# A change to a kernel

A Trainium2 kernel in raw Bass. Each change is traced through the code before it is run; then its result is given, and at the end why.

## The inputs

From the reference program:

~~~python
D_MODEL = 1024
BATCH = 1
SEQ = 256
DEPTH = 2
A_HEADS = 4
A_KEY_DIM = 128
A_VAL_DIM = 128
A_KEY_WIDTH = A_HEADS * A_KEY_DIM
A_WIDTH = A_HEADS * A_VAL_DIM
HGRN_CHUNK = 64
B_WIDTH = D_MODEL - A_WIDTH
B_BLOCKS = 8
B_BLOCK_DIM = B_WIDTH // B_BLOCKS
B_CONV = 4
RG_C = 8.0
C_HEADS = 16
C_HEAD_DIM = D_MODEL // C_HEADS
Q_BLOCK = 128
D_FF = 2816
FFN_CONV = 3
EPS = 1e-6
N_EVEN = (DEPTH + 1) // 2
N_ODD = DEPTH // 2
EVEN_SIZES = (A_KEY_WIDTH, A_KEY_WIDTH, A_WIDTH, A_WIDTH, B_WIDTH, B_WIDTH)
EVEN_IN = sum(EVEN_SIZES)
ODD_SIZES = (D_MODEL, D_MODEL, D_MODEL, C_HEADS)
ODD_IN = sum(ODD_SIZES)
N_MIXERS = 2
N_EVEN_2 = (DEPTH + 1) // 2
N_ODD_2 = DEPTH // 2
MLA_HEADS = 16
QK_NOPE = 64
QK_ROPE = 32
V_DIM = 64
Q_LORA = 384
KV_LORA = 256
MLA_IN = Q_LORA + KV_LORA + QK_ROPE
ROPE_THETA = 10000.0
NEG_INF = -1e30
S5_GROUP = 16
S5_GROUPS = D_MODEL // S5_GROUP
S5_STATE = 64
DT_MIN = 0.001
DT_MAX = 0.1
N_EXPERTS = 8
TOP_K = 2
D_FF_EXPERT = 3584
def setup_inputs(seed=0):
    out = dict(first_inputs(seed))
    for name, value in second_inputs(seed + 1).items():
        if name != "x":
            out[name + "_2"] = value
    return out
def setup_inputs(seed=0):
    import zlib
    import numpy as np
    out = dict(_drawn_inputs(seed))
    spreads = {}
    factors = {'hgrn_lb_logits': 4.924,
     'rg_ba': 8.0,
     'rg_bx': 8.0,
     'ffn_conv_b': 3.364,
     'mix_norm_2': 2.893,
     'mla_q_norm_2': 8.0,
     'mla_kv_norm_2': 5.224,
     's5_lambda_re_2': 64.0,
     's5_lambda_im_2': 26.824,
     's5_log_dt_2': 39.2,
     's5_b_re_2': 59.384,
     's5_b_im_2': 50.248,
     's5_c_re_2': 29.936,
     's5_c_im_2': 51.24,
     'ffn_norm_2': 3.825}
    for name, (base, spread) in spreads.items():
        noise = np.random.default_rng([zlib.crc32(name.encode()), seed]).standard_normal(out[name].shape)
        drawn = base * np.exp(spread * noise) if base else spread * noise
        out[name] = __import__('jax').numpy.asarray(drawn.astype(out[name].dtype))
    for name, factor in factors.items():
        out[name] = (out[name] * factor).astype(out[name].dtype)
    return out
~~~

## The kernel

This version passes the check below. Parts that the changes do not touch are left out, as marked.

~~~python
from contextlib import ExitStack
import numpy as np
import concourse.bass as bass
from concourse import mybir
P = 128
T = 256
D = 1024
KD = D // P
HEADS = 16
HD = D // HEADS
ROPE = 32
EPS = 1e-6
# ... lines 13 to 20 left out
EXPERTS = 8
# ... lines 22 to 30 left out
UP, DOWN = 2 * D, D
RING = 4
PLACES = 2 * RING
# ... lines 34 to 41 stand in the diff
F32 = mybir.dt.float32
ALU = mybir.AluOpType
ACT = mybir.ActivationFunctionType
AX = mybir.AxisListType
TURN_A = 6.28125
TURN_B = float(np.float32(np.floor((2 * np.pi - TURN_A) * 2.0**21) / 2.0**21))
TURN_C = float(np.float32(2 * np.pi - TURN_A - TURN_B))
INV_TURN = float(np.float32(1 / (2 * np.pi)))
# ... lines 50 to 58 left out
def phase_units(name):
# ... lines 60 to 65 left out
    if name == "mla_uv":
        return [2 * D]
# ... lines 68 to 117 left out
CST = {}
_t = 0
for _name, _c in [("ident", P), ("mask", P), ("rot", P), ("chunk", T), ("time", T), ("iota8", 8), ("before", P), ("pair", PAIRS)]:
# ... lines 121 to 123 left out
class Order:
    def __init__(self, eng, sem):
        self.eng, self.sem, self.n = eng, sem, 0
    def mark(self, instruction):
        instruction.then_inc(self.sem, 1)
        self.n += 1
        return self.n
    def wait(self, n=None):
        self.eng.wait_ge(self.sem, self.n if n is None else n)
def build_program(nc, a):
    ctx = ExitStack()
    with ctx:
# ... lines 136 to 145 left out
        proj = sb("proj", [P, 20, T])
        vtok = sb("vtok", [P, 2, D])
# ... lines 148 to 157 left out
        stat = sb("stat", [P, HEADS, 9])
        tiny = sb("tiny", [P, 24, 8])
        idx = sb("idx", [P, 2, 8], mybir.dt.uint32)
# ... lines 161 to 167 stand in the diff
        rot = cst[:, CST["rot"]:CST["rot"] + P]
        chunk_mask = cst[:, CST["chunk"]:CST["chunk"] + T]
        time_row = cst[:, CST["time"]:CST["time"] + T]
        before = cst[:, CST["before"]:CST["before"] + P]
# ... lines 172 to 175 left out
        def part(start, tiles=1):
            return scr[:, start * T:(start + tiles) * T]
        ps = ctx.enter_context(nc.psum_tensor("ps", [P, 8, 512], F32))
# ... lines 179 to 196 left out
        def y_sum(d):
            return ps[:, d // 5, d % 5 * CAP:d % 5 * CAP + CAP]
        def pair(f, k):
            return ps[:, 4 + f % 2 * 2 + k, 0:T]
        def gate_up(f, k):
            return ps[:, 4 + f % 2, k * CAP:(k + 1) * CAP]
# ... lines 203 to 238 left out
        at = {n: sem("at_" + n) for n in (
# ... lines 240 to 248 left out
        combined, first_copied = sem("combined"), sem("first_copied")
        moe_loaded = [sem(f"moe_loaded{i}") for i in range(PLACES)]
        moe_free = sem("moe_free")
# ... lines 252 to 258 stand in the diff
        st = part(24, 6)
        vt = vtok[0:CHUNK].rearrange("p a (b n) -> p (a b) n", n=P)
        kt = yT[0:CHUNK].rearrange("p a (b n) -> p (a b) n", n=P)
        sc = proj[0:CHUNK, 4:8].rearrange("p a n -> p (a n)")
        xc = part(30, 4).rearrange("p (a n) -> p a n", a=4)
        rm = part(34, 4).rearrange("p (a n) -> p a n", a=4)
        ra, gr_, gi_ = proj[:, 8:12], mixT[:, 4:8], sq[:, 4:8]
        gbuf, vbuf, hid = ([part(4 * k + i) for i in range(4)] for k in range(3))
        gnorm, vnorm = ([part(24 + 2 * k + i) for i in range(2)] for k in range(2))
        UNITS = FF_TILES // FT_UNIT
        x_half = [[hT[:, 4 * i:4 * i + 4, g * P:(g + 1) * P] for i in range(2)] for g in range(2)]
        x_sum = [vtok[:, i // 2, i % 2 * 512:i % 2 * 512 + 512].rearrange("p (c n) -> p c n", c=4)
# ... lines 271 to 281 left out
        raw = [part(4 + 2 * k, 2).rearrange("p (f n) -> p f n", f=2) for k in range(2)]
        scaled2 = [part(24 + 2 * k, 2).rearrange("p (f n) -> p f n", f=2) for k in range(2)]
        acted2 = [part(2 * i, 2).rearrange("p (f n) -> p f n", f=2) for i in range(2)]
        hid2 = [part(8 + 2 * i, 2).rearrange("p (f n) -> p f n", f=2) for i in range(2)]
        def mid(k, n):
            return sq[:, 4 * k + n, 0:P]
        vals2 = part(28, 2).rearrange("p (f n) -> p f n", f=2)
# ... lines 289 to 295 left out
        mraw = part(0, 6).rearrange("p (a n) -> p a n", a=6)
        mnorm = part(6, 5).rearrange("p (a n) -> p a n", a=5)
        qpe_raw = part(12, 4).rearrange("p (a n) -> p a n", a=4)
        kpe, cos, sin, ang, turns, red, mag_ = (part(i) for i in (16, 17, 18, 19, 20, 21, 11))
        mask3 = part(22, 2)[:, 0:3 * P]
        posf = scr[0:1, 24 * T:25 * T]
        onesrow = scr[0:1, 25 * T:25 * T + P]
        tmp = part(30, 2).rearrange("p (a n) -> p a n", a=2)
        pbuf, pTs = ([scr[:, (at_ + 3 * i) * P:(at_ + 3 * i + 3) * P] for i in range(4)]
                     for at_ in (2 * 26, 2 * 32))
        halves = [part(i, 2).rearrange("p (a n) -> p a n", a=4)
                  for i in (*range(0, 12, 2), *range(20, 34, 2))]
        sv = halves[0]
        ss, scs, sA, sB, sC, sD = (halves[1 + 2 * i:3 + 2 * i] for i in range(6))
# ... lines 310 to 316 stand in the diff
        ysum = part(26, 3)[:, 0:KD * CAP].rearrange("p (a n) -> p a n", a=KD)
        posm = part(24)[:, 0:2 * 8].rearrange("p (g n) -> p g n", g=2)
        sel = part(25)[:, 0:2 * 8].rearrange("p (g n) -> p g n", g=2)
        mixd = [part(32)[:, 0:P], part(32)[:, P:2 * P]]
        s5p = part(34, 3).rearrange("p (a n) -> p a n", a=24)
        k0T = part(37).rearrange("p (q n) -> p q n", q=KD)
        abar = mixT[:].rearrange("p a n -> p (a n)").rearrange("p (r t c) -> p r t c", r=2, t=S5_TILES)
        aT = proj[:, 8:16].rearrange("p a n -> p (a n)").rearrange("p (r q n) -> p r q n", r=2, q=KD)
        caT = part(12, 8).rearrange("p (r q n) -> p r q n", r=2, q=KD)
        xin = yT[:].rearrange("p a n -> p (a n)").rearrange("p (g d) -> p g d", g=2)
        spare = [part(20, 4), part(28, 4)]
# ... lines 328 to 330 left out
        bT = vtok[:].rearrange("p r (q n) -> p r q n", n=P)
        cT = yT[:].rearrange("p a n -> p (a n)").rearrange("p (r q n) -> p r q n", r=2, q=KD)
        DT, LA, ANG, TRN, RED, MAG, SIN, ABS, COS, AR, AI, DEN, GR, GI, PHI, S1, AFULL, MAG2, PHI2 = range(19)
        (LMAX, LD0, LD1, LD2, LSUM, LREC, LB, OML, SPA, SPE, SPL, SPM, SP4, SP8, LG0, LG1, MX0, MX1,
         IX0, IX1, CB0, CB1, GA, GB) = range(24)
        scale_of = {"fox": 1.0, "mla": float(np.float32((HD + ROPE) ** -0.5))}
        at0 = {"fox": 0, "mla": HEADS}
        mix_at = {"fox": KD, "mla": 2 * KD}
        mix0 = {"even_out": 0, "odd_out": KD, "mla_o": 2 * KD}
        tile_slots = [(len(LOADED) - SLOTS + h // 2) % SLOTS for h in range(PLACES)]
# ... lines 341 to 353 stand in the diff
        def _(sp):
            for g in range(2):
                sp.dma_start(xin[:, g], a["x"][g]).then_inc(x_loaded[g], 16)
# ... lines 357 to 362 left out
            for name in STREAM:
                sizes, u0, w = phase_units(name), UNIT0[name], a["w_" + name]
                def load(u, unit, name=name, sizes=sizes, w=w, u0=u0):
                    sp.wait_ge(slot_free, unit + u0 + 1)
                    sp.dma_start(slots[(u0 + u) % SLOTS][:, 0:sizes[u]],
                                 w[bass.ds(unit, 1), :, 0:sizes[u]].rearrange("o p n -> p (o n)")
                                 ).then_inc(slot_loaded[(u0 + u) % SLOTS], 16)
                fours = len(sizes) // SLOTS if name in FFN and name != "ffn2" else 0
                if fours:
                    with sp.Fori(0, fours) as i:
                        for u in range(SLOTS):
                            load(u, i * SLOTS + u)
                for u in range(fours * SLOTS, len(sizes)):
                    if name == "even_in" and u == 0:
                        continue
                    load(u, u)
# ... lines 379 to 388 left out
            def load_tile(h, unit):
                sp.dma_start(places[h], a["w_moe"][bass.ds(unit, 1), :, :].rearrange(
# ... lines 391 to 394 left out
            for h in range(RING):
                sp.wait_ge(moe_free, RING + h + 1)
                load_tile(h, TILES - RING + h)
            with sp.Fori(2, TILES // RING - 1) as i:
                for h in range(RING):
                    sp.wait_ge(moe_free, i * RING + h + 1)
                    load_tile(RING + h, i * RING + h)
            for g in range(2):
                sp.wait_ge(out_taken, 2 * (g + 1))
                sp.dma_start(a["out"][g], proj[:, 0:8].rearrange("p a n -> p (a n)")[
                    :, g * D:(g + 1) * D]).then_inc(out_stored, 16)
            sp.wait_ge(out_stored, 32)
        @block.gpsimd
        def _(pool):
            pool.memset(ones[:, :], 1.0).then_inc(cleared, 1)
            pool.memset(xbp[:, :, 0:3], 0.0).then_inc(cleared, 1)
# ... lines 411 to 418 stand in the diff
            pool.wait_ge(hg["scopied"], 2)
            pool.affine_select(out=sc, in_=sc, pattern=[[0, 16], [1, CHUNK]], base=0,
                               channel_multiplier=-1, compare_op=ALU.is_ge, fill=0.0
                               ).then_inc(hg["masked"], 1)
            pool.wait_ge(mix_ready, KD)
# ... lines 424 to 445 stand in the diff
            for n in range(4):
                pool.indirect_dma_start(
                    out=returned[n], out_offset=None, in_=rows_out,
                    in_offset=bass.IndirectOffsetOnAxis(ap=back_row[:, n:n + 1], axis=0)
# ... lines 450 to 452 left out
        def _(act):
            own = Order(act, act_own)
            def squares(name, src, ready, first, at_=0):
                for c in range(dict(NORMS)[name]):
                    act.wait_ge(ready, first + c + 1)
                    act.activation(sq[:, at_ + c], src[:, c], ACT.Square).then_inc(sq_ready, 1)
# ... lines 459 to 560 left out
            def attention(kind):
                n0 = at0[kind]
                p0 = n0 // 2
                def exponents(h):
# ... lines 565 to 567 left out
                    act.activation(pbuf[h % 4][:, 0:P], ps[:, 4 + h % 4, 0:P], ACT.Exp,
                                   bias=stat[:, h, 3:4], scale=scale_of[kind],
                                   accum_out=stat[:, h, 5:6])
                    act.activation(pbuf[h % 4][:, P:3 * P], ps[:, 4 + h % 4, P:3 * P], ACT.Exp,
                                   bias=stat[:, h, 4:5], scale=scale_of[kind],
# ... lines 573 to 600 left out
            def take_values(n0, scale=None):
                for i in range(4):
                    act.wait_ge(at["vtile"], n0 + i + 1)
                    half, g = divmod(i, 2)
                    act.activation(vtok[:, g, half * 512:half * 512 + 512], ps[:, 2 * g + half, :],
                                   ACT.Copy, scale=1.0 if scale is None else scale[:, g:g + 1]
                                   ).then_inc(at["vtaken"], 1)
            def fox():
# ... lines 609 to 614 left out
                own.wait()
                own.mark(act.activation(fa, fa, ACT.Exp, scale=-1.0))
                own.wait()
# ... lines 618 to 683 left out
            def s5_parameters(k):
# ... lines 685 to 691 left out
                own.wait()
                act.activation(s5p[:, COS], s5p[:, ABS], ACT.Sin, scale=-1.0,
                               bias=float(np.pi / 2)).then_inc(s5["trig"], 1)
            def mla():
# ... lines 696 to 702 left out
                own.wait()
# ... lines 704 to 720 left out
            def s5_mixer():
# ... lines 722 to 729 left out
                def sincos(q):
# ... lines 731 to 734 left out
                    own.wait()
                    act.activation(scs[q % 2], scs[q % 2], ACT.Sin, scale=-TWO_PI_SAFE,
                                   bias=float(np.pi / 2)).then_inc(s5["sincos"], 1)
# ... lines 738 to 772 left out
            def take_tokens(half):
                act.wait_ge(mo["hturned"], half + 1)
                for g in range(2):
# ... lines 776 to 778 left out
                    if half == 0:
                        own.wait()
                        own.mark(act.activation(col[:, 26 + g:27 + g], col[:, 24 + g:25 + g], ACT.Copy,
                                                bias=EPS, scale=1.0 / D))
                    own.wait()
                if half:
                    for g in range(2):
                        act.activation(col[:, g:g + 1], col[:, 24 + g:25 + g], ACT.Sqrt,
                                       bias=col[:, 26 + g:27 + g], scale=1.0 / D).then_inc(rt["root"], 1)
# ... lines 788 to 797 left out
            def experts():
# ... lines 799 to 811 left out
                with act.Else():
                    experts_gathered()
                    act.activation(stat[:, 0, 0:1], ones[:, 0:1], ACT.Sqrt)
                    act.wait_ge(moe_free, RING + EXPERTS * FE_TILES)
# ... lines 816 to 818 left out
                    act.wait_ge(mo["ystored"], 16 * (EXPERTS - 1))
# ... lines 820 to 831 left out
            def final_norm():
                for g in range(2):
                    for half in range(2):
# ... lines 835 to 839 left out
                        own.wait()
# ... lines 841 to 843 left out
                    own.wait()
                    act.activation(col[:, 4 + g:5 + g], col[:, 25 + 2 * g:26 + 2 * g], ACT.Sqrt,
                                   bias=col[:, 28 + g:29 + g], scale=1.0 / D).then_inc(fin["root"], 1)
            act.wait_ge(cleared, 1)
            own.mark(act.activation(stat[:, 0, 0:1], ones[:, 0:1], ACT.Sqrt))
            for g in range(2):
# ... lines 850 to 852 left out
                own.wait()
                act.activation(col[:, g:g + 1], col[:, 24 + g:25 + g], ACT.Sqrt, bias=EPS,
                               scale=1.0 / D).then_inc(lead_act, 1)
# ... lines 856 to 860 left out
            own.wait()
            own.mark(act.activation(tiny[:, SPE, 0:4], tiny[:, SPA, 0:4], ACT.Exp, scale=-1.0))
            own.wait()
# ... lines 864 to 885 left out
        def _(pe):
# ... lines 887 to 920 left out
            def linear(phase, src, ready, first, some=None, ring=WORK, bank0=4):
                tiles, k = LINEAR[phase]
                per = UNIT_TILES if k == KD else tiles
                for i in some or range(tiles):
# ... lines 925 to 936 left out
                    if i % per == per - 1 or i == tiles - 1:
                        pe.wait_ge(tile_ready, n + 1)
                        pe.sem_inc(slot_free, 1)
# ... lines 940 to 950 left out
            def feed_forward(phase):
# ... lines 952 to 1000 left out
                pe.sem_inc(slot_free, 1)
            def dense_seven(phase):
# ... lines 1003 to 1071 left out
                pe.sem_inc(slot_free, 1)
            def hgrn_rglru():
                tiles = LINEAR["even_in"][0]
                def project(i):
# ... lines 1076 to 1089 left out
                    if i % UNIT_TILES == UNIT_TILES - 1 or i == tiles - 1:
                        pe.wait_ge(tile_ready, i + 1)
                        pe.sem_inc(slot_free, 1)
# ... lines 1093 to 1183 left out
            def attention(kind, products):
# ... lines 1185 to 1207 left out
                def output(p):
                    pe.wait_ge(at["eventaken"], p0 + p + 1)
                    pe.wait_ge(at["oddtaken"], p0 + p + 1)
                    if p >= 2:
                        pe.wait_ge(mix_ready, mix_at[kind] + p - 1)
# ... lines 1213 to 1219 left out
                pe.wait_ge(at["vtaken"], 4 if kind == "fox" else 8)
# ... lines 1221 to 1239 left out
            def values(phase, src, k, n0):
                units = len(phase_units(phase))
                for half in range(2):
# ... lines 1243 to 1251 left out
                    if units == 2 or half == 1:
                        pe.wait_ge(at["vtile"], n0 + 2 * half + 2)
                        pe.sem_inc(slot_free, 1)
# ... lines 1255 to 1315 left out
            def s5_mixer():
# ... lines 1317 to 1350 left out
                def glu(i, chunks):
# ... lines 1352 to 1363 left out
                    if chunks[-1] == KD - 1:
                        m.then_inc(tile_ready, 1)
                        if i % UNIT_TILES == UNIT_TILES - 1 or i == 2 * KD - 1:
                            pe.wait_ge(tile_ready, n + 1)
                            pe.sem_inc(slot_free, 1)
                pe.wait_ge(s5["bbar"], 2)
                for n in range(16):
                    r, q = divmod(n, 8)
                    m = pe.transpose(ps[:, 4 + n // 4, (n % 4) * P:(n % 4 + 1) * P],
                                     bbar[:, r, 4 * q:4 * q + 4, :].rearrange("p t c -> p (t c)"),
                                     ident)
# ... lines 1375 to 1386 left out
                for n in range(16):
# ... lines 1388 to 1390 left out
                    m = pe.transpose(ps[:, 4 + n // 4, (n % 4) * P:(n % 4 + 1) * P],
                                     abar[:, r, 4 * q:4 * q + 4, :].rearrange("p t c -> p (t c)"),
                                     ident)
# ... lines 1394 to 1418 left out
            def turn_tokens(c):
# ... lines 1420 to 1422 left out
                for g in range(2):
                    m = pe.transpose(turned_chunk(g, c), xT[:, c, g * P:(g + 1) * P], ident)
# ... lines 1425 to 1431 left out
            def router():
# ... lines 1433 to 1443 left out
                for c in range(KD):
                    m = pe.matmul(ps[:, 6 + c // 4, c % 4 * P:c % 4 * P + P],
                                  v("final_norm", c).to_broadcast([P, P]), ident, start=True, stop=True,
# ... lines 1447 to 1449 left out
            def experts_dense():
                pe.sem_inc(mo["gathered"], 2 * EXPERTS)
                pe.wait_ge(rt["comb"], 2)
                pe.wait_ge(fin["rowtaken"], 2)
                for e in range(EXPERTS):
                    for g in range(2):
                        m = pe.matmul(acc(e)[:, g * P:(g + 1) * P],
                                      tiny[:, CB0 + g, e:e + 1].to_broadcast([P, P]), ident,
# ... lines 1458 to 1462 left out
                for c in range(KD):
                    for g in range(2):
                        m = pe.matmul(ps[:, 4 + c // 2, c % 2 * T + g * P:c % 2 * T + (g + 1) * P],
                                      vtok[:, g, c * P:(c + 1) * P], mixd[g], start=True, stop=True,
# ... lines 1467 to 1470 left out
                for b in range(4):
                    pe.matmul(ps[:, b, 0:1], ident, mask[:, 0:1], start=True, stop=False,
                              skip_group_check=True)
                def expert(e, first=False, last=False):
                    def place(f):
                        if first and f < RING or last and f >= FE_TILES - RING:
                            return f % RING
                        return RING + f % RING
                    def up(f):
                        if first and f < RING:
                            pe.wait_ge(moe_loaded[f], 16)
                        elif last and f >= FE_TILES - RING:
                            pe.wait_ge(moe_loaded[f % RING], 32)
                        else:
                            pe.wait_ge(moe_loaded[RING + f % RING], e * (16 * GROUPS) + 16 * (f // RING))
# ... lines 1486 to 1508 left out
                pe.wait_ge(moe_free, RING + EXPERTS * FE_TILES)
                pe.sem_inc(acc_ready, KD)
                pe.wait_ge(x_ready, X_VERSION["mf"] * KD)
                for c in range(KD):
                    for g in range(2):
                        m = pe.transpose(out_chunk(g, c), xT[:, c, g * P:(g + 1) * P], ident)
# ... lines 1515 to 1541 stand in the diff
                    for d in range(KD):
                        m = pe.transpose(ps[0:CAP, bank0 + d // 4, d % 4 * P:d % 4 * P + P],
                                         ysum[:, d], ident)
                        if d % 4 == 3:
                            m.then_inc(mo["yturned"], 1)
                def turn_place():
                    pe.wait_ge(mo["weighted"], 2)
                    for g in range(2):
                        m = pe.transpose(ps[0:CAP, 2, g * P:(g + 1) * P], weighted[:, g], ident)
# ... lines 1551 to 1555 left out
                def up(j, place, loads, inputs=None):
                    pe.wait_ge(moe_loaded[place], loads)
                    for k in range(2):
                        for c in range(KD):
                            if inputs is not None and k == 0 and c % 4 == 0:
                                pe.wait_ge(mo["xready"], inputs + c // 4)
                            for s in range(0, P, STRIP):
                                o = (k * KD + c) * P + s
                                m = pe.matmul(gate_up(j, k)[s:s + STRIP],
                                              ups[place][:, o:o + STRIP], xg[:, c], start=c == 0,
                                              stop=c == KD - 1, skip_group_check=True)
                        m.then_inc(up_ready, 1)
                def down(j, place, hids):
                    pe.wait_ge(hid_ready, hids)
                    for d in range(KD):
                        for s in range(0, P, STRIP):
                            o = d * P + s
                            m = pe.matmul(y_sum(d)[s:s + STRIP], downs[place][:, o:o + STRIP],
                                          hid[j][:, 0:CAP], start=False, stop=False,
                                          skip_group_check=True)
                    m.then_inc(moe_free, 1)
                def four(e, i, first=False, before_last=False, last=False):
# ... lines 1578 to 1580 left out
                    for j in range(RING):
                        here = j if lead else RING + j
                        if j + 1 < RING:
# ... lines 1584 to 1586 left out
                        elif not last:
                            up(0, RING, at(16, 16), at(2, 3))
                        down(j, here, at(RING, FT0["moe"] + j + 1))
                def open_sums(copies):
                    if copies is not None:
                        pe.wait_ge(mo["yetaken"], copies)
# ... lines 1593 to 1613 stand in the diff
                    four(EXPERTS - 2, i)
                turn_place()
                open_sums(2 * (EXPERTS - 2) + 2)
# ... lines 1617 to 1628 left out
            def experts():
                pe.sem_inc(moe_free, RING)
                pe.wait_ge(mo["flag"], 1)
                pe.wait_ge(mo["posm"], 2)
# ... lines 1633 to 1637 left out
            pe.sem_inc(slot_free, SLOTS)
# ... lines 1639 to 1644 left out
            for c in range(KD):
                if c == KD // 2:
                    pe.wait_ge(lead_dve, 3)
                for g in range(2):
                    m = pe.transpose(acc(c)[:, g * P:(g + 1) * P], vtok[:, g, c * P:(c + 1) * P], ident)
# ... lines 1650 to 1674 left out
        def _(dve):
            own = Order(dve, dve_own)
            def step(instruction):
                own.mark(instruction)
                own.wait()
# ... lines 1680 to 1717 left out
            def hgrn_rglru():
# ... lines 1719 to 1747 left out
                own.wait()
# ... lines 1749 to 1792 left out
                for h in range(A_HEADS):
# ... lines 1794 to 1798 left out
                    if h == 0:
                        dve.wait_ge(mo["scattered"], ZEROED)
# ... lines 1801 to 1841 left out
            def fox():
# ... lines 1843 to 1857 left out
                dve.tensor_copy(col[:, 0:2], ps[:, 0, 0:2]).then_inc(at["rcoltaken"], 1)
# ... lines 1859 to 1872 left out
            def feed_forward(phase, conv):
# ... lines 1874 to 1881 left out
                def convolve(j, f, half, buf, done, count):
# ... lines 1883 to 1886 left out
                    dve.wait_ge(conv_step, count)
# ... lines 1888 to 1955 left out
            def dense_seven(phase, conv):
                layer = {"ffn0": 0, "ffn1": 1}.get(phase, 0)
                def take_up(u, k):
# ... lines 1959 to 1963 left out
                    own.wait(own.n - 1)
                    own.mark(dve.tensor_tensor(u4, u2, product(k, P5), ALU.add))
                    own.mark(dve.tensor_tensor(u3, u2, product(k, P7), ALU.add))
                    own.wait(own.n - 1)
                    own.mark(dve.tensor_tensor(raw[k][:, 1, 0:P], u4, product(k, P3), ALU.add))
                    own.wait(own.n - 1)
                    own.mark(dve.tensor_tensor(raw[k][:, 0, P:T], u3, product(k, P4), ALU.subtract))
                    own.mark(dve.tensor_tensor(raw[k][:, 1, P:T], u3, product(k, P5), ALU.add))
                    own.wait()
                    dve.tensor_tensor(scaled2[k], raw[k], rstd[:, None, :].to_broadcast([P, 2, T]),
                                      ALU.mult).then_inc(up_scaled, 1)
                def convolve(u, half, src, dst):
                    count, first = 3 * HID0[phase] + 6 * u, half * 2 + 1
# ... lines 1977 to 1983 left out
                    for j in range(2):
                        dve.wait_ge(conv_step, count + first + j)
# ... lines 1986 to 2120 left out
            def s5_mixer():
# ... lines 2122 to 2136 left out
                own.wait()
                phase(0)
                for q in range(KD):
# ... lines 2140 to 2153 left out
                    own.wait()
# ... lines 2155 to 2159 left out
                    own.wait()
# ... lines 2161 to 2168 left out
                    own.wait()
# ... lines 2170 to 2172 left out
                    own.wait()
# ... lines 2174 to 2192 left out
            def router():
                dve.wait_ge(rt["logits"], 1)
                ix = tiny[:, IX0:IX0 + 2, :]
                lg = [col[:, 8 + 8 * g:16 + 8 * g] for g in range(2)]
                dve.tensor_copy(col[:, 8:24], ps[:, 2, 0:16]).then_inc(rt["sums"], 1)
# ... lines 2198 to 2200 left out
                own.wait()
                for g in range(2):
                    own.mark(dve.max_index(idx[:, g, :], tiny[:, MX0 + g, :], lg[g]))
                own.wait()
                step(dve.tensor_copy(ix, idx[:, :, :]))
                for g in range(2):
                    own.mark(dve.tensor_scalar(tiny[:, LD0 + g, :], iota8, tiny[:, IX0 + g, 1:2], None,
                                               ALU.is_equal))
                own.wait()
                for g in range(2):
                    dve.scalar_tensor_tensor(out=sel[:, g], in0=iota8, scalar=tiny[:, IX0 + g, 0:1],
# ... lines 2212 to 2214 left out
                step(dve.reciprocal(col[:, 2:4], col[:, 0:2]))
                for g in range(2):
                    dve.tensor_scalar(tiny[:, GA, g:g + 1], tiny[:, MX0 + g, 1:2],
                                      tiny[:, MX0 + g, 0:1], col[:, 2 + g:3 + g], ALU.subtract,
# ... lines 2219 to 2222 left out
                own.mark(dve.scalar_tensor_tensor(
                    out=posm[:].rearrange("p g n -> p (g n)"), in0=ps[:, 3, 0:16], scalar=1.0,
                    in1=sel[:].rearrange("p g n -> p (g n)"), op0=ALU.add, op1=ALU.mult))
                own.wait()
                dve.tensor_scalar(crowded[:, :], tiny[:, LMAX, 0:1], float(CAP), None, ALU.is_gt
# ... lines 2228 to 2235 stand in the diff
                step(dve.tensor_tensor(tiny[:, GA, 0:2], tiny[:, GA, 0:2], tiny[:, GB, 0:2],
                                       ALU.mult))
                for g in range(2):
                    own.mark(dve.tensor_scalar(tiny[:, LG0 + g, :], iota8, tiny[:, IX0 + g, 0:1],
                                               tiny[:, GB, g:g + 1], ALU.is_equal, ALU.mult))
                    own.mark(dve.tensor_scalar(tiny[:, LD0 + g, :], iota8, tiny[:, IX0 + g, 1:2],
                                               tiny[:, GA, g:g + 1], ALU.is_equal, ALU.mult))
                own.wait()
                for g in range(2):
# ... lines 2245 to 2252 stand in the diff
                            out=where[:, 2 * g + k, :], in0=iota8, scalar=tiny[:, IX0 + g, k:k + 1],
# ... lines 2254 to 2271 stand in the diff
                    dve.wait_ge(fin["root"], g + 1)
                    step(dve.reciprocal(col[:, 6 + g:7 + g], col[:, 4 + g:5 + g]))
                    for half in range(2):
                        dve.scalar_tensor_tensor(
                            out=tokens(2 * g + half), in0=tokens(2 * g + half),
                            scalar=col[:, 6 + g:7 + g], in1=gain_row[:, half * 512:(half + 1) * 512],
                            op0=ALU.mult, op1=ALU.mult).then_inc(out_taken, 1)
            def experts_gathered():
                count = cst[:, CST["time"] + T // 2:CST["time"] + T // 2 + CAP]
                def take_input(e):
                    for b in range(2):
                        dve.wait_ge(mo["gathered"], 2 * e + b + 1)
                        dve.tensor_tensor(
                            xg[:, 4 * b:4 * b + 4],
                            ps[:, (2 if e else 0) + b, 0:4 * CAP].rearrange("p (c n) -> p c n", c=4),
                            v("ffn_norm", 8 + 4 * b, 4).rearrange("p (c o) -> p c o", o=1
                                                                  ).to_broadcast([P, 4, CAP]),
                            ALU.mult).then_inc(mo["xready"], 1)
                def weights(e):
                    for g in range(2):
                        dve.tensor_scalar(weighted[:, g], count, posm[:, g, e:e + 1],
                                          tiny[:, CB0 + g, e:e + 1], ALU.is_equal, ALU.mult
                                          ).then_inc(mo["weighted"], 1)
                def hidden(e, f):
                    n = e * FE_TILES + FT0["moe"] + f
                    dve.wait_ge(gate_act, n + 1)
                    dve.tensor_tensor(hid[f % 4][:, 0:CAP], gbuf[f % 4][:, 0:CAP],
                                      gate_up(f, 1), ALU.mult).then_inc(hid_ready, 1)
                def take_sums(e):
                    dve.wait_ge(moe_free, RING + (e + 1) * FE_TILES)
                    for d, n in ((0, 5), (5, 3))[0:1 if e == EXPERTS - 1 else 2]:
                        dve.tensor_copy(ysum[:, d:d + n], ps[:, d // 5, 0:n * CAP].rearrange(
                            "p (a n) -> p a n", a=n)).then_inc(mo["yetaken"], 1)
                def take_turned(e):
                    if e:
                        dve.wait_ge(mo["ystored"], 16 * e)
                    for b in range(1 if e == EXPERTS - 1 else 2):
                        dve.wait_ge(mo["yturned"], 2 * e + b + 1)
                        dve.tensor_copy(ye[:, b * 512:(b + 1) * 512],
                                        ps[0:CAP, (2 if e == EXPERTS - 1 else 6) + b, :]
# ... lines 2312 to 2315 left out
                def add_returned(n):
                    g, k = divmod(n, 2)
                    step(dve.scalar_tensor_tensor(
                        out=tok[:, g], in0=returned[n], scalar=tiny[:, (GB, GA)[k], g:g + 1],
                        in1=tok[:, g] if k else vtok[:, g], op0=ALU.mult, op1=ALU.add))
                take_input(0)
                dve.wait_ge(mo["htaken"], 4)
                for e in range(EXPERTS):
                    for f in range(FE_TILES):
                        if f % RING == 0 and f < FE_TILES - RING:
                            if f == 0:
                                dve.wait_ge(mo["xready"], 2 * GROUPS * e + 2)
                            dve.sem_inc(mo["xready"], 2)
                        if f == FE_TILES - 1 and e < EXPERTS - 1:
# ... lines 2330 to 2339 stand in the diff
                            weights(e + 1)
                        if e == EXPERTS - 1 and f == 1:
                            dve.wait_ge(mo["pturned"], 1)
                            dve.tensor_copy(place, ps[0:CAP, 2, 0:T]).then_inc(mo["place"], 1)
# ... lines 2344 to 2347 left out
                    take_sums(e)
                take_turned(EXPERTS - 1)
                for n in range(4):
# ... lines 2351 to 2357 stand in the diff
                        dve.tensor_scalar(mixd[g], ident, col[:, 2 + g:3 + g], None, ALU.mult
                                          ).then_inc(rt["diag"], 1)
                    dve.wait_ge(rt["taken"], 4)
# ... lines 2361 to 2368 left out
            for g in range(2):
                dve.wait_ge(lead_act, g + 1)
                step(dve.reciprocal(col[:, 2 + g:3 + g], col[:, g:g + 1]))
                for some in ((slice(0, D),), (slice(0, D // 2), slice(D // 2, D)))[g]:
                    dve.tensor_scalar(vtok[:, g, some], xin[:, g, some], col[:, 2 + g:3 + g], None,
# ... lines 2374 to 2381 left out
            own.wait()
# ... lines 2383 to 2440 left out
def ffn_units(gate, up, down):
# ... lines 2442 to 2445 left out
    out[:, :, 2] = down.reshape(n, FT_UNIT, P, D).transpose(0, 2, 1, 3).reshape(n, P, -1)
# ... lines 2447 to 2449 left out
def layouts(i):
    f = {}
    f["x"] = i["x"].reshape(2, P, D)
    q, forget, values, gates, xb, yb = np.split(i["even_w_in"][0], 6, axis=1)
# ... lines 2454 to 2457 left out
    f["w_odd_qk"] = linear_units(odd[:, :2 * D], phase_units("odd_qk"))
    f["w_odd_v"] = odd[:, 2 * D:3 * D].reshape(KD, P, 2, 512).transpose(2, 1, 0, 3).reshape(2, P, -1)
    f["wf"] = odd[:, 3 * D:].reshape(KD, P, HEADS).transpose(1, 0, 2)
# ... lines 2461 to 2474 left out
    f["w_mla_uk"] = linear_units(w[:, :, :HD].reshape(KV_LORA, D), phase_units("mla_uk"))
    f["w_mla_uv"] = w[:, :, HD:].reshape(2, P, D).transpose(1, 0, 2).reshape(1, P, -1)
    f["w_mla_o"] = linear_units(i["mla_w_o_2"][0], phase_units("mla_o"))
    f["w_s5_in"] = linear_units(i["s5_w_in_2"][0], phase_units("s5_in"))
    w = i["s5_w_glu_2"][0].reshape(D, 2, KD, P).transpose(0, 2, 1, 3).reshape(D, 2 * D)
# ... lines 2480 to 2531 left out
def kernel(**inputs):
# ... lines 2533 to 2538 left out
    tensors = {n: nc.dram_tensor("in_" + n, x.shape, _mybir.dt.from_np(x.dtype),
                                 kind="ExternalInput").ap() for n, x in arrays.items()}
# ... lines 2541 to 2544 left out
~~~

## The check

Each version is built for the chip and then run in the instruction-level simulator with its race detector on. The run must end, and the outputs must be finite and agree with the reference within bounds. A version can fail by a data race, a semaphore race, a deadlock, NaN or inf, wrong values, a read of memory that it has not written, or a refusal by the build. The simulator fills memory that was never written with NaN and refuses most reads of bytes that still belong to an earlier tile. The race detector takes semaphore waits and drains, with what follows from them, as order. Queue order serves between TensorE's matmuls and transposes, except in the row-tile case below; on another engine it does not order a compute instruction's write after an earlier compute instruction's read, whatever the distance. It also counts as data races, when nothing orders them, two engines on one PSUM bank and 32-partition quadrant, reads included; two matmuls from different row tiles of one tiling mode into one bank and quadrant; and two Pool instructions in which different Q7 cores both read or both write the same 16 partitions, the cores being counted from each operand's start partition. A wait on an engine's compute instruction covers its earlier compute instructions. Most reads of SBUF or PSUM bytes last written under another tensor's name are refused, padding included.

## Change 1, to the kernel above

~~~diff
--- before.py
+++ after.py
@@ -34,8 +34,9 @@
 GROUPS = FE_TILES // RING
 TILES = EXPERTS * FE_TILES
 WEIGHTED_AT = 16
+PICKS_AT = 8
 RETURN_AT = 16
-ZEROED = 16 * (EXPERTS + 3)
+ZEROED = 16 * 3
 CAP = 88
 FT_UNIT = 2
 STRIP = 64
@@ -161,7 +162,6 @@
         col = sb("col", [P, 32])
         crowded = sb("crowded", [P, 1], mybir.dt.int32)
         pos_i = sb("pos_i", [1, T], mybir.dt.int32)
-        rows_in = nc.dram_tensor("rows_in", (EXPERTS * T, D), F32, kind="Internal").ap()
         rows_out = nc.dram_tensor("rows_out", ((EXPERTS + 2) * CAP, D), F32, kind="Internal").ap()
         ident = cst[:, CST["ident"]:CST["ident"] + P]
         mask = cst[:, CST["mask"]:CST["mask"] + P]
@@ -252,7 +252,7 @@
         mo = {n: sem("mo_" + n) for n in (
             "sel", "pos", "posm", "flag", "hturned", "htaken", "pick", "gathered", "xready", "place",
             "yetaken", "yturned", "yeready", "spread", "weighted", "pturned", "rows",
-            "scattered", "loaded", "ystored", "returned")}
+            "scattered", "ystored", "returned")}
         out_turned, out_stored = sem("out_turned"), sem("out_stored")
         kh, lf, bc, eb, en, ed = (part(4 * i, 4) for i in range(6))
         qd, kd, ku, oo, rr = lf, en, ed, kh, bc
@@ -310,7 +310,7 @@
         tok = proj[:, 0:8].rearrange("p a n -> p (a n)").rearrange("p (g d) -> p g d", g=2)
         gain_row = yT[:, 0:4].rearrange("p a n -> p (a n)")
         xg = part(12, 3)[:, 0:KD * CAP].rearrange("p (a n) -> p a n", a=KD)
-        first_picks = [part(i)[:, 0:2 * CAP].rearrange("p (g n) -> p g n", g=2) for i in (22, 23)]
+        picks_of = [part(i)[:, 0:2 * CAP].rearrange("p (g n) -> p g n", g=2) for i in (22, 23)]
         ye = part(18, 4)[0:CAP]
         weighted = part(17)[:, 0:2 * CAP].rearrange("p (g n) -> p g n", g=2)
         place = part(23)[0:CAP]
@@ -341,13 +341,11 @@
         places = [slots[s][:, h % 2 * (UP + DOWN):(h % 2 + 1) * (UP + DOWN)]
                   for h, s in enumerate(tile_slots)]
         ups, downs = [x[:, 0:UP] for x in places], [x[:, UP:UP + DOWN] for x in places]
-        hrow = proj[:, 8:16].rearrange("p a n -> p (a n)").rearrange("p (g d) -> p g d", g=2)
-        xl = proj[0:CAP, 16:20].rearrange("p a n -> p (a n)")
         returned = [yT[:, 4:8].rearrange("p a n -> p (a n)"),
                     xbp[:].rearrange("p a n -> p (a n)")[:, 0:D],
                     rgw[:].rearrange("p k j n -> p (k j n)"), part(34, 4)]
         where = part(25)[:, 16:64].rearrange("p (n c) -> p n c", c=8)
-        slot_row, back_row = idx[:, 0, 0:4], idx[:, 0, 4:8]
+        back_row = idx[:, 0, 4:8]
         no_rows = mixT[0:CAP, 0:4].rearrange("p a n -> p (a n)")
         block = ctx.enter_context(nc.Block())
         @block.sync
@@ -411,8 +409,6 @@
             pool.memset(no_rows, 0.0).then_inc(cleared, 1)
             pool.wait_ge(late_loaded, 16 * 4)
             pool.wait_ge(cleared, 3)
-            for e in range(EXPERTS):
-                pool.dma_start(rows_in[e * T:e * T + CAP, :], no_rows).then_inc(mo["scattered"], 16)
             for e in range(EXPERTS - 1, EXPERTS + 2):
                 pool.dma_start(rows_out[e * CAP:(e + 1) * CAP, :], no_rows
                                ).then_inc(mo["scattered"], 16)
@@ -424,22 +420,9 @@
             for b in (0, 2):
                 pool.tensor_copy(mask3[:, b * P:(b + 1) * P], mask).then_inc(at["maskmade"], 1)
             pool.memset(mask3[:, P:2 * P], 0.0).then_inc(at["maskmade"], 1)
-            def load(e):
-                if e > 2:
-                    pool.wait_ge(mo["loaded"], 16 * (e - 2))
-                pool.dma_start(xl, rows_in[e * T:e * T + CAP, :]).then_inc(mo["loaded"], 16)
             pool.wait_ge(mo["scattered"], ZEROED)
-            pool.wait_ge(mo["rows"], 3)
-            for n in range(4):
-                pool.indirect_dma_start(
-                    out=rows_in, out_offset=bass.IndirectOffsetOnAxis(ap=slot_row[:, n:n + 1], axis=0),
-                    in_=hrow[:, n // 2], in_offset=None).then_inc(mo["scattered"], 16)
-            pool.wait_ge(mo["scattered"], ZEROED + 16 * 4)
-            load(2)
+            pool.wait_ge(mo["rows"], 1)
             for e in range(EXPERTS - 1):
-                if e + 3 < EXPERTS:
-                    pool.wait_ge(mo["gathered"], 2 * (e + 3))
-                    load(e + 3)
                 pool.wait_ge(mo["yeready"], 2 * e + 2)
                 pool.dma_start(rows_out[e * CAP:(e + 1) * CAP, :], ye).then_inc(mo["ystored"], 16)
             pool.wait_ge(mo["ystored"], 16 * (EXPERTS - 1))
@@ -1515,27 +1498,17 @@
                     if c % 4 == 3:
                         m.then_inc(out_turned, 1)
             def experts_gathered():
-                def gather(e):
-                    pe.wait_ge(mo["pick"], 2 * e + 2)
+                def gather(picks, picked, bank0=2):
+                    pe.wait_ge(mo["pick"], picks)
                     for b in range(2):
                         for k in range(4):
                             c = 4 * b + k
                             for g in range(2):
                                 for s in range(0, P, STRIP):
-                                    m = pe.matmul(ps[s:s + STRIP, 2 * e + b, k * CAP:(k + 1) * CAP],
+                                    m = pe.matmul(ps[s:s + STRIP, bank0 + b, k * CAP:(k + 1) * CAP],
                                                   vtok[:, g, c * P + s:c * P + s + STRIP],
-                                                  first_picks[e][:, g], start=g == 0, stop=g == 1,
+                                                  picked[:, g], start=g == 0, stop=g == 1,
                                                   skip_group_check=True)
-                        m.then_inc(mo["gathered"], 1)
-                def turn_rows(loads):
-                    pe.wait_ge(mo["loaded"], loads)
-                    for b in range(2):
-                        for k in range(4):
-                            for s in range(0, P, STRIP):
-                                o = (4 * b + k) * P + s
-                                m = pe.matmul(ps[s:s + STRIP, 2 + b, k * CAP:(k + 1) * CAP],
-                                              xl[:, o:o + STRIP], ident[0:CAP, 0:CAP],
-                                              start=True, stop=True, skip_group_check=True)
                         m.then_inc(mo["gathered"], 1)
                 def turn_sums(copies, bank0=6):
                     pe.wait_ge(mo["yetaken"], copies)
@@ -1593,21 +1566,21 @@
                     for b in range(2):
                         pe.matmul(ps[:, b, 0:1], ident, mask[:, 0:1], start=True, stop=False,
                                   skip_group_check=True)
-                gather(0)
+                gather(2, picks_of[0], 0)
                 up(0, 0, 16, 1)
                 open_sums(None)
                 four(0, 0, first=True)
-                gather(1)
+                gather(4, picks_of[1])
                 with pe.Fori(1, GROUPS) as i:
                     four(0, i)
-                turn_rows(16)
+                gather(6, picks_of[1])
                 open_sums(2)
                 pe.wait_ge(fin["rowtaken"], 2)
                 turn_sums(2)
                 with pe.Fori(1, EXPERTS - 2) as e:
                     with pe.Fori(0, GROUPS) as i:
                         four(e, i)
-                    turn_rows(e * 16 + 16)
+                    gather(e * 2 + 6, picks_of[1])
                     open_sums(e * 2 + 2)
                     turn_sums(e * 2 + 2)
                 with pe.Fori(0, GROUPS) as i:
@@ -2228,8 +2201,8 @@
                                   ).then_inc(mo["flag"], 1)
                 dve.tensor_scalar(posm[:], posm[:], -1.0, None, ALU.add).then_inc(mo["posm"], 2)
                 dve.wait_ge(mo["posm"], 2)
-                picks(0)
-                picks(1)
+                picks(0, picks_of[0])
+                picks(1, picks_of[1])
                 dve.wait_ge(rt["exp"], 1)
                 step(dve.tensor_scalar(tiny[:, GB, 0:2], tiny[:, GA, 0:2], 1.0, None, ALU.add))
                 step(dve.reciprocal(tiny[:, GB, 0:2], tiny[:, GB, 0:2]))
@@ -2245,8 +2218,8 @@
                     dve.tensor_tensor(tiny[:, CB0 + g, :], tiny[:, LG0 + g, :], tiny[:, LD0 + g, :],
                                       ALU.add).then_inc(rt["comb"], 1)
                 dve.wait_ge(rt["comb"], 2)
-                slot_rows()
-            def slot_rows():
+                back_rows()
+            def back_rows():
                 for g in range(2):
                     for k in range(2):
                         own.mark(dve.scalar_tensor_tensor(
@@ -2254,18 +2227,16 @@
                             in1=posm[:, g], op0=ALU.is_equal, op1=ALU.mult))
                 own.wait()
                 step(dve.tensor_reduce(where[:, 4, 0:4], where[:, 0:4, :], AX.X, ALU.add))
-                for at_, rows in ((0, T), (4, CAP)):
-                    own.mark(dve.scalar_tensor_tensor(
-                        out=where[:, 5, at_:at_ + 4].rearrange("p (g k) -> p g k", g=2),
-                        in0=tiny[:, IX0:IX0 + 2, 0:2], scalar=float(rows),
-                        in1=where[:, 4, 0:4].rearrange("p (g k) -> p g k", g=2),
-                        op0=ALU.mult, op1=ALU.add))
-                own.wait()
-                dve.tensor_copy(idx[:, 0, :], where[:, 5, :]).then_inc(mo["rows"], 1)
-            def picks(e):
+                step(dve.scalar_tensor_tensor(
+                    out=where[:, 5, 4:8].rearrange("p (g k) -> p g k", g=2),
+                    in0=tiny[:, IX0:IX0 + 2, 0:2], scalar=float(CAP),
+                    in1=where[:, 4, 0:4].rearrange("p (g k) -> p g k", g=2),
+                    op0=ALU.mult, op1=ALU.add))
+                dve.tensor_copy(back_row, where[:, 5, 4:8]).then_inc(mo["rows"], 1)
+            def picks(e, buf):
                 count = cst[:, CST["time"] + T // 2:CST["time"] + T // 2 + CAP]
                 for g in range(2):
-                    dve.tensor_scalar(first_picks[e][:, g], count, posm[:, g, e:e + 1], col[:, 2 + g:3 + g],
+                    dve.tensor_scalar(buf[:, g], count, posm[:, g, e:e + 1], col[:, 2 + g:3 + g],
                                       ALU.is_equal, ALU.mult).then_inc(mo["pick"], 1)
             def final_norm():
                 for g in range(2):
@@ -2330,10 +2301,9 @@
                             dve.wait_ge(up_ready, 2 * (e * FE_TILES + FT0["moe"] + f) + 2)
                             take_input(e + 1)
                         hidden(e, f)
-                        if e == 0 and f in (RING, RING + 1):
-                            g = f - RING
-                            dve.tensor_scalar(hrow[:, g], vtok[:, g], col[:, 2 + g:3 + g], None,
-                                              ALU.mult).then_inc(mo["rows"], 1)
+                        if e < EXPERTS - 2 and f == PICKS_AT:
+                            dve.wait_ge(mo["gathered"], 2 * (e + 1) + 2)
+                            picks(e + 2, picks_of[1])
                         if e and f == 0:
                             take_turned(e - 1)
                         if e == EXPERTS - 2 and f == WEIGHTED_AT:
@@ -2351,7 +2321,6 @@
                     add(n, 4 + n).then_inc(fin["tokens"], 1)
             def experts():
                 with dve.If(dve.value_load(crowded[0:1, 0:1], min_val=0, max_val=1) == 1):
-                    dve.sem_inc(mo["rows"], 2)
                     dve.sem_inc(mo["yeready"], 2 * EXPERTS)
                     dve.sem_inc(dve_own, 4)
                     for g in range(2):
~~~

### Trace

1. The diff, in order.
- Constants: `PICKS_AT = 8` is new. `ZEROED` falls from 16*11 to 48.
- `rows_in` (DRAM), the semaphore `loaded`, `hrow`, `xl` and `slot_row` go. `first_picks` becomes `picks_of`, still on parts 22 and 23. `back_row` stays at `idx[:, 0, 4:8]`.
- Pool: eight zeroing DMAs, four scatters and the `load` DMAs go. The wait on `rows` falls from 3 to 1.
- PE: `gather(picks, picked, bank0=2)` replaces both the old `gather` and `turn_rows`. It reads `vtok` and a picks buffer and writes banks 0,1 or 2,3.
- DVE: `picks(e, buf)`; `slot_rows` becomes `back_rows`; a new `picks(e + 2, picks_of[1])` at f == 8 replaces the `hrow` writes. The dense branch loses `sem_inc(mo["rows"], 2)`.

2. `ZEROED`. The remaining loop `for e in range(EXPERTS - 1, EXPERTS + 2)` runs for e = 7, 8, 9, which is three DMAs of 16, so 48. DVE's `wait_ge(mo["scattered"], ZEROED)` before reuse of `no_rows` and Pool's own wait both ask for the full total. The Trainium skill's DMA page says only the full count means that all data landed, and 48 is the full sum. Blocks 7 to 9 fit `rows_out`, which has 10 blocks of 88 rows.

3. Who raises `rows`? Only `dve.tensor_copy(back_row, ...).then_inc(mo["rows"], 1)`, once. It is called from `router`, ahead of the branch on `crowded`, so the dense path reaches 1 as well. Dropping `sem_inc(mo["rows"], 2)` there matches the lower wait.

4. `back_rows` operands. `where[:, 4, 0:4]` is written by a `step`, then `where[:, 5, 4:8]` by another `step`, and the copy reads only 4:8. Columns 0:4 of row 5 are now unwritten, and no printed line reads them. The earlier reader of `idx`, `step(dve.tensor_copy(ix, idx[:, :, :]))`, completes before the new copy into `idx[:, 0, 4:8]`. Shapes: in0 is [P, 2, 2], in1 is [P, 2, 2] and out is [P, 2, 2].

5. `pick` counts. `router` calls `picks(0, ...)` and `picks(1, ...)`, giving 2 and 4. In the expert loop, e = 0 gives 6, e = 1 gives 8, and so on to e = 5 giving 16. PE waits 2, 4, 6, and then in `Fori(1, EXPERTS - 2)` with e = 1..5 it waits `e * 2 + 6` = 8, 10, 12, 14, 16. The gathers therefore serve experts 0, 1, 2 and 3..7. Each expert is served once, by its own `posm[:, g, e:e + 1]`.

6. Can picks for e+2 overwrite `picks_of[1]` while PE still reads it? DVE first runs `wait_ge(mo["gathered"], 2 * (e + 1) + 2)`. Trip e = 0 asks for 4, which is expert 1's gather complete. Trip e = 1 asks for 6, expert 2's. Trip e = 5 asks for 14, expert 6's. The increment sits on the last matmul of each b, and completion covers earlier PE instructions, so this write follows the reads.

7. Could these waits form a cycle? For e = 0, PE issues `gather(4, picks_of[1])` straight after `four(0, 0, first=True)`, and pick 4 was reached in the router, so `gathered` 4 needs nothing from f = 8. For e = 1, `gathered` 6 is raised after expert 0's last group, before most of expert 1's tiles. The PE wait for pick 6 at the end of expert 0 needs DVE at e = 0, f = 8, while PE has by then issued all 28 tiles. For e = 5, pick 16 comes at f = 8, and the matching PE wait follows tile 27. No cycle appears.

8. PSUM banks 2 and 3. `take_input` reads `(2 if e else 0) + b`. Expert 0 lies in 0,1 through `gather(2, picks_of[0], 0)`; all others lie in 2,3. May gather e+2 overwrite before `take_input(e + 1)` has read? `take_input(e + 1)` runs at f == 27 of expert e. The last `four(e, i)` contains `up(0, RING, at(16, 16), at(2, 3))`, whose `pe.wait_ge(mo["xready"], inputs + c // 4)` waits for both halves. The offset is set by partly hidden lines, but the DVE increments per expert are six fours' `sem_inc(..., 2)` plus two from `take_input`, in agreement with `2 * GROUPS * e + 2`. The gather follows that wait in PE order. `gate_up` lives in 4,5, `turn_sums` before the last expert's in 6,7 and `y_sum` in 0,1, so none of these meets a gather in 2,3.

9. Accumulation. For each k the two g matmuls use `start=g == 0, stop=g == 1`, and strips s = 0 and 64 lie in separate quadrants. The next k's start clears bits of the bank only after the former group ended. All gather matmuls have K = 128 and operands that start at partition 0, so no differing row tiles arise from them.

10. Is `vtok` still the token rows at expert 7's gather? Printed later users are `add_returned`, which reads `vtok[:, g]` as the residual, and the dense path's reads. That final read needs the same contents, so no overwrite is expected in between. The old code scaled by `col[:, 2 + g:3 + g]` into `hrow`; `picks` applies the same factor. In the printed gathered path nothing rewrites `col[:, 2:4]` before `final_norm`, which uses 4 to 7 and 24 upward.

11. Part 23's lifetime. `place = part(23)[0:CAP]` is written at e = 7, f = 1 after `wait_ge(mo["pturned"], 1)`. PE's `turn_place` comes after the e = 5 gather and expert 6's groups, so the last read of `picks_of[1]` precedes it. Buffers active meanwhile are gbuf (0–3), hid (8–11), xg (12–14), weighted (17), ye (18–21), posm (24), sel and where (25), ysum (26–28) and `returned[3]` (34–37). None touches 22 or 23. `posm` itself is still needed by `weights`.

12. Removed Pool waits. The waits on `gathered` guarded only `xl`. Each store of `ye` keeps `wait_ge(mo["yeready"], 2 * e + 2)`, and the indirect reads keep `ystored` at 16*7. `back_row` is covered by `rows`. The fill of `returned` comes long after, behind the store chain. Whether hidden lines still name `loaded`, `hrow` or `xl` cannot be seen.

13. DVE bookkeeping. Neither the removed `hrow` writes nor the new picks call `own.mark`, so the `dve_own` balance of 4 between branches (four `add_returned` steps) holds. The new `tensor_scalar` has two pointer scalars from SBUF, both fp32, in a form already used in the router.

14. Weighing. The riskiest access is the rewrite of `picks_of[1]` at f = 8, closed by `dve.wait_ge(mo["gathered"], 2 * (e + 1) + 2)`; next is the reuse of banks 2,3, closed by the `xready` wait inside `four`. No fault is found on the printed lines. The forecast is that the version passes, with the residual doubt in left-out lines.

Verdict before the run: it passes the check (chance of passing: 88 in 100).

### Result

The version passed the check. It also gave the right result on a Trainium2 chip.

## Why change 1 passed

A near version deadlocked:

~~~text
DeadlockException: Deadlock detected!
simulate(): machine quiescent with 43 timeline(s) still parked — deadlock:
  core 0 I-14552: parked on SemWait { wait: SyncWait { sync_type: semaphore, id: 240, ant_name: Some("mo_gathered"), wait_mode: sem_ge_imm, wait_value: Some(3), wait_reg: None }, receive_overhead_ns: 7 }
  core 0 I-15162: parked on SemWait { wait: SyncWait { sync_type: semaphore, id: 232, ant_name: Some("moe_free"), wait_mode: sem_ge_reg, wait_value: None, wait_reg: Some("SP_tmp_295") }, receive_overhead_ns: 0 }
[cut]
~~~

From that version to this one (the hunks that bear on the fault; 2 others are left out):

~~~diff
--- before.py
+++ after.py
@@ -1571,7 +1571,8 @@
                 open_sums(None)
                 four(0, 0, first=True)
+                gather(4, picks_of[1])
                 with pe.Fori(1, GROUPS) as i:
                     four(0, i)
-                gather(4, picks_of[1])
+                gather(6, picks_of[1])
                 open_sums(2)
                 pe.wait_ge(fin["rowtaken"], 2)
@@ -1580,5 +1581,5 @@
                     with pe.Fori(0, GROUPS) as i:
                         four(e, i)
-                    gather(e * 2 + 4, picks_of[1])
+                    gather(e * 2 + 6, picks_of[1])
                     open_sums(e * 2 + 2)
                     turn_sums(e * 2 + 2)
@@ -2303,6 +2302,7 @@
                             take_input(e + 1)
                         hidden(e, f)
-                        if 0 < e < EXPERTS - 1 and f == PICKS_AT:
-                            picks(e + 1, picks_of[1])
+                        if e < EXPERTS - 2 and f == PICKS_AT:
+                            dve.wait_ge(mo["gathered"], 2 * (e + 1) + 2)
+                            picks(e + 2, picks_of[1])
                         if e and f == 0:
                             take_turned(e - 1)
~~~

The easiest place to break is the order of PE's gather against its own last `four` of the same expert. That `four` issues `up(0, RING, at(16, 16), at(2, 3))`, whose `pe.wait_ge(mo["xready"], inputs + c // 4)` needs the next expert's input. DVE makes it in `take_input(e + 1)`, which first waits for `2 * (e + 1) + b + 1` on `gathered`. So the gather for expert e + 1 must be issued before expert e's last `four`.

`gather(4, picks_of[1])` before `with pe.Fori(1, GROUPS)` does this for expert 1; `gather(6, picks_of[1])` and `gather(e * 2 + 6, picks_of[1])` keep one expert ahead. In the near version `gather(4, picks_of[1])` stood after that loop. At the end of expert 0, PE waited for `xready`, while `take_input(1)` waited for `gathered` to reach 3, which only the later gather raises. The message's park on `mo_gathered` with value 3 is likely that DVE wait; SP's park on `moe_free` follows from the stopped tiles.

Running ahead also needs `picks(e + 2, picks_of[1])` to come after expert e + 1's gather, so that it does not overwrite picks still being read; the wait on `gathered` at `2 * (e + 1) + 2` states this order. The deciding rule, that a wait must not precede its own supplier, comes from the code and the message.

The trace in hindsight. The forecast was right. Steps 5 and 7 decided it. The recounts hold: `pick` reaches 16 at e = 5, the waits are 4 to 14, and an expert has 28 tiles. `xready` gains six times 2 plus 2, which is 14 per expert.

Step 7 tested only the new `picks` waits. It left out `take_input`'s wait on `gathered`, the cycle that stopped the near version; the needed fact stood apart, in step 8's `xready` wait. Step 14 therefore named a lesser risk first. Steps 3, 8, 10 and 12 leaned partly on left-out lines, and the run settles the doubts of steps 10 and 12 about `vtok` and leftover names.

To carry over. When a producer such as a gather is moved between software-pipelined loops, list every wait inside the loop that consumes its result, including a prefetch in the last trip, and check that the producer is issued before that trip.
